# A change to a kernel

A Trainium2 kernel in raw Bass. Each change is traced through the code before it is run; then its result is given, and at the end why.

## The inputs

From the reference program:

~~~python
D_MODEL = 1024
BATCH = 1
SEQ = 512
DEPTH = 2
DEC_BATCH = 8
DEC_SEQ = 1
PAST_LEN = 1024
PAGE_SIZE = 128
N_HEADS = 16
HEAD_DIM = 64
KV_HEADS_A = 4
KV_HEADS_B = 2
G_A = N_HEADS // KV_HEADS_A
G_B = N_HEADS // KV_HEADS_B
IDX_HEADS = 8
IDX_DIM = 64
TOPK_MAX = 256
WINDOW = 128
Q_BLOCK = 128
N_BUCKETS = 32
MAX_DISTANCE = 128
D_FF = 4 * D_MODEL
ALPHA = (2 * DEPTH) ** 0.25
BETA = (8 * DEPTH) ** -0.25
N_A_LAYERS = (DEPTH + 1) // 2
N_B_LAYERS = DEPTH // 2
LN_EPS = 1e-5
NEG = -1e30
ATTN_SCALE = HEAD_DIM ** -0.5
IDX_SCALE = IDX_HEADS ** -0.5 * IDX_DIM ** -0.5
A_SIZES = [N_HEADS * HEAD_DIM, KV_HEADS_A * HEAD_DIM, KV_HEADS_A * HEAD_DIM, IDX_HEADS * IDX_DIM, IDX_DIM, IDX_HEADS]
A_IN = sum(A_SIZES)
A_SPLIT_POINTS = [int(c) for c in np.cumsum(A_SIZES)[:-1]]
B_SIZES = [N_HEADS * HEAD_DIM, KV_HEADS_B * HEAD_DIM, KV_HEADS_B * HEAD_DIM]
B_IN = sum(B_SIZES)
B_SPLIT_POINTS = [int(c) for c in np.cumsum(B_SIZES)[:-1]]
~~~

The reference program's inputs, by name, type and shape:

~~~text
x_prompt: float32 [1, 512, 1024]
x_sample: float32 [8, 1, 1024]
cache_k: float32 [1, 80, 128, 4, 64]
cache_v: float32 [1, 80, 128, 4, 64]
cache_idx_k: float32 [1, 80, 128, 64]
state_win_k: float32 [1, 8, 128, 2, 64]
state_win_v: float32 [1, 8, 128, 2, 64]
page_table: int32 [8, 8]
rel_bias_table: float32 [32, 16]
a_w_in: float32 [1, 1024, 2120]
a_w_out: float32 [1, 1024, 1024]
a_idx_ln_g: float32 [1, 64]
a_idx_ln_b: float32 [1, 64]
b_w_in: float32 [1, 1024, 1280]
b_w_out: float32 [1, 1024, 1024]
b_sink: float32 [1, 16]
ln1_g: float32 [2, 1024]
ln1_b: float32 [2, 1024]
ln2_g: float32 [2, 1024]
ln2_b: float32 [2, 1024]
mlp_w1: float32 [2, 1024, 4096]
mlp_w2: float32 [2, 4096, 1024]
~~~

## The kernel

This version passes the check below. Parts that the changes do not touch are left out, as marked.

~~~python
from contextlib import ExitStack
import math
import numpy as np
import concourse.bass as bass
from concourse import mybir
F32 = mybir.dt.float32
F32R = mybir.dt.float32r
I32 = mybir.dt.int32
ALU = mybir.AluOpType
ACT = mybir.ActivationFunctionType
AXX = mybir.AxisListType.X
P = 128
D = 1024
KT = D // P
# ... lines 15 to 33 left out
A_IN, A_OUT, MLP0, B_IN, B_OUT, MLP1, U_END = 0, 14, 22, 86, 96, 104, 168
CHUNKS = 4
SKEW = 768
POOL_LO = (8, 16)
LO_SKIP = POOL_LO[1] - POOL_LO[0]
# ... lines 39 to 56 left out
A11, A12, S4, A22, S3, S1, S2 = range(7)
BANK = {A12: 0, S4: 1, A22: 2, S3: 3, S1: 4, S2: 5, A11: 6}
HOME = (4, 0, 5, 1, 6, 2, 7, 3)
class Sevens:
# ... lines 61 to 66 left out
    def products(self, p, block):
        order = (S4, A11, S3, S1, S2) if p == 0 else (A11, S4, S3, S1, S2)
        return 5 * self.pair(p) + order.index(block) + 1
    def splits(self, p, block):
        return 4 * self.pair(p) + {A11: 1, S4: 2, S3: 3, S1: 4, S2: 4}[block]
# ... lines 72 to 150 left out
def program(nc, io):
    with ExitStack() as ctx:
# ... lines 153 to 195 left out
        WHI = place("WHI", [P, 2, KT, P], F32R)
        WLO = place("WLO", [P, 2, KT, P], F32R)
# ... lines 198 to 201 left out
        WRAW = place("WRAW", [P, 3, KT, P], at=words[0])
# ... lines 203 to 271 left out
        slot_hi = (WHI[:, 0], WHI[:, 1], WQ[:, 0], WK[:, 0],
                   WBT[:, 0:KT, 0:P], WBT[:, 0:KT, P:2 * P])
        slot_lo = (WLO[:, 0], WLO[:, 1], WQ[:, 1], WK[:, 1],
# ... lines 275 to 287 left out
        raw_in = [sem("raw_in0"), sem("raw_in1")]
# ... lines 289 to 300 left out
        hi_done = sem("hi_done")
        lo_pool, lo_dve = sem("lo_pool"), sem("lo_dve")
# ... lines 303 to 340 left out
        blk_hi, blk_lo, s_sum, prod = sem("blk_hi"), sem("blk_lo"), sem("s_sum"), sem("prod")
# ... lines 342 to 344 left out
        def wait_product(eng, sv, p, block):
            if block in (A12, A22):
# ... lines 347 to 384 left out
        def load_values(eng, q, numbers):
            eng.wait_ge(unit_done, A_OUT)
# ... lines 387 to 400 left out
        def _(sp):
            def load_unit(u, slot):
                sp.dma_start(WRAW[:, slot, :, :].rearrange("p k m -> p (k m)"),
# ... lines 404 to 432 left out
            with sp.Fori(1, POOL_LO[0] // 2) as i:
                for s in range(2):
                    early(i, s)
            early(POOL_LO[0] // 2, 0)
# ... lines 437 to 442 left out
            early(POOL_LO[0] // 2, 1)
# ... lines 444 to 449 left out
            for u in range(POOL_LO[0] + 2, POOL_LO[1]):
                sp.wait_ge(lo_pool, u - 1 - POOL_LO[0])
                load_unit(u, u % 2)
                some = late[2 * (u - POOL_LO[0] - 2):][:2]
# ... lines 454 to 460 left out
            sp.wait_ge(lo_pool, LO_SKIP)
            for s in range(2):
                load_unit(POOL_LO[1] + s, s)
# ... lines 464 to 472 left out
            with sp.Fori(POOL_LO[1] // 2 + 1, B_IN // 2 + 4) as i:
# ... lines 474 to 494 left out
                for q in range(4):
                    sp.wait_ge(x_odd, 24 + 4 * g + q + 1)
                    k, c = slice(2 * q, 2 * q + 2), slice(TG * g, TG * g + TG)
                    sp.dma_start(io["yT"][:, k, c], X32[:, k, c]).then_inc(outs, 16)
            sp.wait_ge(outs, 16 * (9 + 8))
        @block.gpsimd
        def _(pool):
            nc.gpsimd.memset(NAT[:, 4, :], 0.0).then_inc(z_nat, 1)
            nc.gpsimd.memset(QB[:], 0.0).then_inc(z_qb, 1)
            pool.wait_ge(pt_in, 16)
            for half in range(2):
                for c in range(4 - half * IDX_SP):
                    for pg in range(NPG):
                        load_index_page(pool, half, c, pg, idx_in)
            def low_part(u, slot):
                pool.wait_ge(hi_done, u + 1)
                nc.gpsimd.tensor_tensor(WLO[:, slot], WRAW[:, slot], WHI[:, slot].bitcast(F32),
                                        ALU.subtract).then_inc(lo_pool, 1)
            for n in (6, 7):
                for pg in range(NPG):
                    load_page(pool, n, pg)
            numbers = page_numbers(pool, 1, V_HALF + V_LATE)
            pool.wait_ge(ds_mm, 3)
            nc.gpsimd.memset(QB[:], 0.0).then_inc(z_qb, 1)
            for pg in range(4):
                load_page(pool, 3, pg)
            for u in range(POOL_LO[0], A_OUT):
                low_part(u, u % 2)
                if u < POOL_LO[0] + 4:
# ... lines 524 to 531 stand in the diff
                                        CST[:, C_WIN:C_WIN + 2 * P], ALU.add
                                        ).then_inc(bwin, 1)
        @block.tensor
        def _(pe):
            def unit(u, slot, hi, lo, waits=None, apart=False):
                w_hi, w_lo = (RNH, RNL) if apart else (WHI, WLO)
                for k in range(KT):
                    if waits and k in waits:
                        waits[k]()
                    for w, parts in ((w_hi, (hi, lo)), (w_lo, (hi,))):
                        tile = w[:, S1 + k // 4, k % 4, :] if apart else w[:, slot, k, :]
                        for x in parts:
                            for g in range(2):
                                mm = pe.matmul(PS[:, 2 * slot + g, 0:TG], tile,
                                               x[:, k, TG * g:TG * g + TG],
                                               start=(k == 0 and w is w_hi and x is hi),
                                               stop=(k == KT - 1 and w is w_lo))
                    if u == A_OUT - 1 and k == KT // 2 - 1:
                        mm.then_inc(x_used, 1)
                mm.then_inc(unit_done, 1)
            def wait_kv(n):
                pl = KV_PLACE[n]
                by_sp, by_pool, by_act = kv_wait(n)
                if by_sp:
                    pe.wait_ge(kv_sp[pl], by_sp)
                if by_pool:
                    pe.wait_ge(kv_pool[pl], by_pool)
                if by_act:
                    pe.wait_ge(kv_act[pl], by_act)
            def wait_lo(u):
                if u < POOL_LO[0]:
                    pe.wait_ge(lo_dve, u + 1)
                elif u < POOL_LO[1]:
                    pe.wait_ge(lo_pool, u + 1 - POOL_LO[0])
# ... lines 566 to 576 left out
            def first_mean(n, ev):
                pe.wait_ge(ev_dve, ev + 1)
# ... lines 579 to 582 left out
            def stats(n, g, ev):
                pe.wait_ge(sqs_done, 9 * n + (6, 9)[g])
                if g == 0:
                    pe.wait_ge(q_ev, 4 * n + 4)
                else:
                    pe.wait_ge(ev_dve, ev + 8)
                c = slice(TG * g, TG * g + TG)
                pe.matmul(PS[:, 4 * g, 0:TG], ones, YS[:, c], start=True, stop=False)
                pe.matmul(PS[:, 4 * g + 1, 0:TG], ones, SQS[:, c], start=True, stop=False)
                pe.matmul(PS[:, 4 * g, 0:TG], ones, YA[:, KT - 1, c], start=False, stop=True)
                pe.wait_ge(sq_done, 12 * n + (8, 12)[g])
                pe.matmul(PS[:, 4 * g + 1, 0:TG], ones, SQQ[:, 1, :], start=False, stop=True
                          ).then_inc(stat_mm, 1)
            def last_units(n, b, hi, lo, ev, waits=None, first=None):
                if first:
                    first()
                for j in range(1 if first else 0, 4):
                    wait_lo(b + j)
                    if ev + j > 1:
                        pe.wait_ge(ev_dve, ev + j - 1)
                    unit(None, j % 2, hi, lo,
                         waits if j == 0 else {2: lambda: first_mean(n, ev)} if j == 1 else None)
                for j in range(4):
                    wait_lo(b + 4 + j)
                    pe.wait_ge(ev_dve, ev + 3 + j // 2)
                    for k in range(KT):
                        part(j, LAST_SLOTS[j], k, 0, hi, lo, half_done)
                for j in range(4):
                    for k in range(KT):
                        if j == 0 and k == 6:
                            stats(n, 0, ev)
                        part(4 + j, LAST_SLOTS[j], k, 1, hi, lo, unit_done)
            def first_quad(n, u, ev):
                def x_there(g, q):
                    pe.wait_ge(x_lo, 8 * n + 4 * g + q + 2)
                def lower_half(q, js):
                    for j in js:
                        if q == 0:
                            wait_lo(u + j)
                        for k in (2 * q, 2 * q + 1):
                            part(j, FIRST_SLOTS[j], k, 0, XH, XL)
                x_there(0, 0)
# ... lines 625 to 633 stand in the diff
                for js, qs in ((range(4), (0, 1)), (range(2), (2, 3)), (range(2, 4), (2, 3))):
                    for q in qs:
                        x_there(1, q)
                        for j in js:
                            for k in (2 * q, 2 * q + 1):
                                part(4 + j, FIRST_SLOTS[j], k, 1, XH, XL, unit_done)
            def mlp(n, base, ev_base):
                hbase = 0 if base == MLP0 else 32
                def two(j, apart=False):
                    for s in range(2):
                        pe.wait_ge(lo_dve, j + (s + base + 1 - LO_SKIP))
                        pe.wait_ge(ev_dve, j + (s + ev_base - 1))
                        unit(None, s, XH, XL, apart=apart and s == 1)
                def first_half(c, i0):
                    if c < SEVEN:
                        if i0 < 3:
                            with pe.Fori(i0, 3) as i:
                                two(c * 16 + i * 2)
                        two(c * 16 + 6, apart=True)
                    else:
                        with pe.Fori(i0, 4) as i:
                            two(c * 16 + i * 2)
                def hidden_there(c):
                    waits = {k: (lambda k=k: pe.wait_ge(hl_done, c * 8 + (hbase + k + 1)))
                             for k in (5, 6, 7)}
                    waits[0] = lambda: pe.wait_ge(hl_done, c * 8 + (hbase + 5))
                    return waits
                layer = hbase // 32
                def sevens(c):
                    sv = Sevens(base, layer, c)
                    ev = ev_base + 16 * c
                    lower, upper = slice(0, TG), slice(TG, TOK)
                    operand = {A11: (HH[:, 0:4, lower], HL[:, 0:4, lower]),
                               S1: (HH[:, 0:4, upper], HL[:, 0:4, upper]),
                               A12: (HH[:, 4:8, lower], HL[:, 4:8, lower]),
                               S4: (HH[:, 4:8, upper], HL[:, 4:8, upper]),
                               S3: (HHX[:, 0], HLX[:, 0]), S2: (HHX[:, 1], HLX[:, 1]),
                               A22: (HHX[:, 2], HLX[:, 2])}
                    def weights_there(p, block):
                        if block in (A12, A22):
# ... lines 674 to 676 left out
                    def bank_there(p, block):
                        q = sv.pair(p)
                        if block in (A12, S4):
                            pe.wait_ge(ev_dve, ev + 7 + 2 * p)
                        elif block in (A22, S3):
                            pe.wait_ge(ev_dve, ev + 8 + 2 * p)
                        elif block == A11 and p == 0:
                            pe.wait_ge(ev_dve, ev + 7)
# ... lines 685 to 688 left out
                    def hidden_block(p, block, k):
# ... lines 690 to 693 left out
                        elif block in (A12, S4):
# ... lines 695 to 697 left out
                    def product(p, block, ks):
# ... lines 699 to 709 left out
                        if ks[-1] == 3:
                            mm.then_inc(unit_done if block in (A12, A22) else prod, 1)
                    whole, three, last = (0, 1, 2, 3), (0, 1, 2), (3,)
                    product(0, A11, three)
                    product(0, A12, whole)
                    product(0, S4, whole)
# ... lines 716 to 738 left out
            def prompt_attention(tn, ktile, vtile, between=None, masked=False, ahead=None):
                n0 = tn.n0
                def logits(i):
# ... lines 742 to 744 left out
                    if tn.by_pair:
                        pe.wait_ge(ev_act, A_OUT + 4 + p)
# ... lines 747 to 958 left out
            last_units(0, A_OUT, XH, XL, 0)
# ... lines 960 to 965 left out
            def input_tiles(j):
# ... lines 967 to 973 left out
                if k0 == 0:
                    wait_lo(B_IN + l)
                    pe.wait_ge(ev_act, A_OUT + l if l > 4 else A_OUT + 2)
                for k in range(k0, k0 + 4):
                    for w, parts in ((WHI, (XH, XL)), (WLO, (XH,))):
                        for x in parts:
                            for g in range(2):
                                mm = pe.matmul(PS[:, g, 0:TG], w[:, l % 2, k, :],
                                               x[:, k, TG * g:TG * g + TG],
                                               start=(k == 0 and w is WHI and x is XH),
                                               stop=(k == KT - 1 and w is WLO))
# ... lines 985 to 1026 left out
            stats(3, 1, 136)
        @block.scalar
        def _(act):
            def high_part(u, slot, static=True):
# ... lines 1031 to 1034 left out
                nc.scalar.activation(WHI[:, slot], WRAW[:, slot], ACT.Copy).then_inc(hi_done, 1)
            def banks(slot):
                return PS[:, 2 * slot:2 * slot + 2, 0:TG]
            def mlp(n, base, ev_base, nxt):
# ... lines 1039 to 1042 left out
                def rectify(c, m, amid=None, after_high=None):
# ... lines 1044 to 1052 left out
                    if amid:
                        amid()
# ... lines 1055 to 1058 left out
                def hidden_sevens(c, j, amid=None, late=None, after_high=None):
                    g, m = SEVEN * layer + c, HOME[j]
                    rectify(c, j, amid, after_high)
# ... lines 1062 to 1078 left out
                def last_of_eight(u):
                    act.wait_ge(raw_in[u % 2], 16 * (u // 2 + 1))
                    nc.scalar.activation(RNH[:, S1:S2 + 1].rearrange("p s k m -> p (s k) m"),
                                         WRAW[:, u % 2], ACT.Copy).then_inc(hi_done, 1)
# ... lines 1083 to 1085 left out
                def block_high(sv, p, block):
                    q, at = sv.pair(p), sv.slot(p, block)
                    if p and block != A11:
                        wait_product(act, sv, p - 1, {A12: A22, S1: S2}.get(block, block))
                    elif p > 1:
                        wait_product(act, sv, p - 2, A11)
                    if block == A11:
                        raw_there(sv, p, A11)
                        nc.scalar.activation(RNH[:, at], WRAW[:, 0, 0:4], ACT.Copy
                                             ).then_inc(blk_hi, 1)
                    elif block == A12:
                        raw_there(sv, p, A12)
                        raw_there(sv, p, A22)
                        nc.scalar.activation(RNH[:, A12:A22 + 1:A22 - A12], WRAW[:, 0:2, 4:8],
                                             ACT.Copy).then_inc(hi_done, 2)
                    elif block == S1:
                        act.wait_ge(s_sum, 3 * q + 2)
                        nc.scalar.activation(RNH[:, S1:S2 + 1], SRAW[:], ACT.Copy
                                             ).then_inc(blk_hi, 1)
                    else:
                        act.wait_ge(s_sum, 3 * q + (1 if block == S3 else 3))
                        nc.scalar.activation(RNH[:, at],
                                             WRAW[:, 2, 0:4] if block == S3 else WRAW[:, 2, 4:8],
                                             ACT.Copy).then_inc(blk_hi, 1)
# ... lines 1110 to 1120 left out
                                             ).then_inc(hh_done, 1)
                    def high_odd(m):
                        act.wait_ge(t_one, pair + HOME[m] + 1)
                        nc.scalar.activation(HH[:, HOME[m], :].rearrange("p (g t) -> p g t", g=2),
                                             HRAW[:, 0:2, :], ACT.Copy).then_inc(hh_done, 1)
                    def high_extra(m):
                        act.wait_ge(t_raw, pair + HOME[m] + 1)
                        nc.scalar.activation(HHX[:, :, HOME[m], :], TRAW[:], ACT.Copy
                                             ).then_inc(ht_done, 1)
                    relu(0)
                    start_sums(0, 0)
                    relu(1)
                    high_even(0)
                    start_sums(0, 2)
                    high_odd(1)
                    start_sums(0, 4)
                    relu(2)
                    start_sums(0, 6)
                    relu(3)
                    start_sums(1, 0, 2)
                    high_even(2)
                    start_sums(1, 4, 6)
                    high_extra(1)
                    high_odd(3)
                    return lambda: high_extra(3)
                for c in range(SEVEN):
                    sv = Sevens(base, layer, c)
                    amid, late = {}, {}
# ... lines 1149 to 1158 stand in the diff
                                      after_high if j == 4 else None)
                    for p in range(1, 4):
                        for block in (A11, A12, S4, S3, S1):
                            block_high(sv, p, block)
                    next_unit(base + 16 * c + 16)
                    next_unit(base + 16 * c + 17)
                for m in range(8):
                    hidden(SEVEN, m)
                    if m == 0 and layer == 0:
                        act.dma_start(BT[:, :, 256:512], bskew[:, :, 127 + 256:127 + 512]
                                      ).then_inc(bt_back, 16)
                act.wait_ge(comb, 7 * layer + 7)
                last_units(n + 1, base + 56, ev_base + 56, nxt)
            def last_units(n, b, ev, nxt):
                last = nxt == U_END
                def high(u, slot):
                    act.wait_ge(raw_in[u % 2], 16 * (u // 2 + 1))
                    nc.scalar.activation(slot_hi[slot], WRAW[:, u % 2], ACT.Copy
                                         ).then_inc(hi_done, 1)
                def square(out, src):
                    nc.scalar.activation(out, src, ACT.Square).then_inc(sq_done, 1)
                def square_half(g, j):
                    if g == 0:
                        act.wait_ge(q_ev, 4 * n + j + 1)
                        if j >= 2:
                            act.wait_ge(sqs_done, 9 * n + 2 + j)
                    else:
                        act.wait_ge(ev_dve, ev + 5 + j)
                        if j >= 2:
                            act.wait_ge(sqs_done, 9 * n + 5 + j)
                    square(SQQ[:, j % 2, :], YA[:, 4 + j, TG * g:TG * g + TG])
# ... lines 1190 to 1232 left out
                square(SQS[:], YA[:, 0, :])
                act.wait_ge(ev_dve, ev + 2)
                square(SQA[:], YA[:, 1, :])
                high(b + 5, 3)
                act.wait_ge(unit_done, b + 3)
                high(b + 6, 0)
                act.wait_ge(ev_dve, ev + 3)
                square(SQB[:], YA[:, 2, :])
                act.wait_ge(unit_done, b + 4)
                high(b + 7, 1)
                act.wait_ge(ev_dve, ev + 4)
                act.wait_ge(sqs_done, 9 * n + 1)
                square(SQA[:], YA[:, 3, :])
                if not last:
                    high(nxt, 4)
                square_half(0, 0)
                if not last:
                    high(nxt + 1, 5)
                for j in range(1, 4):
                    square_half(0, j)
                delta_square(0)
                root(0)
                if not last:
                    act.wait_ge(unit_done, b + 5)
                    high(nxt + 2, 2)
                odd(0, 0)
                x_high(0, 0)
                odd(0, 1)
# ... lines 1261 to 1271 stand in the diff
                odd(0, 3)
                x_high(0, 3)
                root(1)
                if not last:
                    act.wait_ge(unit_done, b + 8)
                    high(nxt + 4, 0)
                    high(nxt + 5, 1)
                for q in range(4):
                    odd(1, q)
                    x_high(1, q)
            def prompt_attention(tn, sink, between=None, evict=None, split=None):
                n0 = tn.n0
                def exps(i):
                    t, p, pairs, lo, hi = tn.steps[i]
                    act.wait_ge(smx, n0 + i + 1)
                    for j, (e, g, at) in enumerate(tn.heads_at(i)):
                        x = tn.pb[i % 3][:, at:at + (hi - lo) * P]
                        ins = nc.scalar.activation(x, x, ACT.Exp, bias=NMX[:, i % 3, j:j + 1],
                                                   accum_out=SM[:, i % 3, j:j + 1])
                    if sink:
                        x = SKE[:, i % 3, 0:2 * pairs]
                        ins = nc.scalar.activation(x, x, ACT.Exp)
                    ins.then_inc(pexp, 1)
                def turned(i):
                    t, p, pairs, lo, hi = tn.steps[i]
                    w = pairs * (hi - lo) * P
                    act.wait_ge(pt_mm, n0 + i + 1)
                    if i >= 2:
# ... lines 1300 to 1360 left out
            for u in range(STATIC_UNITS):
# ... lines 1362 to 1379 left out
                if u == A_OUT - 1:
                    load_first_values(act, 2, numbers)
                act.wait_ge(unit_done, u + 1)
                if u + 2 < A_OUT:
# ... lines 1384 to 1431 left out
            def sample_a(i):
# ... lines 1433 to 1439 left out
                if i in (14, 15):
                    high_part(A_OUT + i - 14, i - 14)
# ... lines 1442 to 1455 left out
            last_units(0, A_OUT, 0, MLP0)
# ... lines 1457 to 1498 left out
        def _(dve):
# ... lines 1500 to 1505 left out
            def low_part(u, slot):
                if isinstance(u, int):
                    dve.wait_ge(hi_done, u + 1)
                V.tensor_tensor(WLO[:, slot], WRAW[:, slot], WHI[:, slot].bitcast(F32),
                                ALU.subtract).then_inc(lo_dve, 1)
            def banks(slot):
                return PS[:, 2 * slot:2 * slot + 2, 0:TG]
            def mlp(n, base, ev_base, nxt):
# ... lines 1514 to 1523 left out
                def hidden_low(c, j, src):
                    m = j if c == SEVEN else HOME[j]
                    dve.wait_ge(hh_done, sq0 + 8 * c + j + 1)
                    V.tensor_tensor(HL[:, m, :].rearrange("p (g t) -> p g t", g=2), src,
                                    HH[:, m, :].bitcast(F32).rearrange("p (g t) -> p g t", g=2),
                                    ALU.subtract).then_inc(hl_done, 1)
                def next_low(c, m):
                    if m < 5 and not (c == 0 and m < 4) or c == SEVEN:
                        low_part(base + 16 * c + m + 2, m % 2)
                s32 = S32[:].rearrange("p (g t) -> p g t", g=2)
                def hidden_sevens(c, j, amid=None):
                    g, m = SEVEN * layer + c, HOME[j]
                    done = ev_base + 16 * c + j + 1
                    if m >= 4:
# ... lines 1538 to 1540 left out
                        if amid:
                            amid()
# ... lines 1543 to 1552 left out
                    if amid:
                        amid()
                    extra_low(c, m)
                def odd_difference():
                    V.tensor_tensor(HRAW[:, 1, :], HRAW[:, 2, :], HRAW[:, 0, :], ALU.subtract
                                    ).then_inc(t_one, 1)
                def odd_sums():
                    after(V.tensor_tensor(TRAW[:, 0, :], HRAW[:, 2, :], S32[:, halves[1]],
                                          ALU.subtract))
                    after(V.tensor_tensor(TRAW[:, 1, :], HRAW[:, 0, :], TRAW[:, 0, :],
                                          ALU.subtract))
                    V.tensor_tensor(TRAW[:, 2, :], S32[:, halves[0]], TRAW[:, 1, :],
                                    ALU.subtract).then_inc(t_raw, 1)
                def extra_low(c, m):
# ... lines 1567 to 1570 left out
                    V.tensor_tensor(HLX[:, :, m, :], TRAW[:], HHX[:, :, m, :].bitcast(F32),
                                    ALU.subtract).then_inc(tl_done, 1)
# ... lines 1573 to 1601 left out
                def weight_sum(sv, p, block):
                    q = sv.pair(p)
                    a12, a22 = WRAW[:, 0, 4:8], WRAW[:, 1, 4:8]
                    if block == S3:
                        u = sv.unit(p, A22)
                        dve.wait_ge(raw_in[u % 2], 16 * (u // 2 + 1))
                        dve.wait_ge(raw_in[(u - 1) % 2], 16 * ((u - 1) // 2 + 1))
                        if q:
                            dve.wait_ge(blk_lo, 4 * q)
                        V.tensor_tensor(WRAW[:, 2, 0:4], WRAW[:, 1, 0:4], WRAW[:, 0, 0:4],
                                        ALU.subtract).then_inc(s_sum, 1)
                    elif block == S1:
                        dve.wait_ge(s_sum, 3 * q + 1)
                        V.tensor_tensor(SRAW[:].rearrange("p s k m -> p s (k m)"),
                                        WRAW[:, 1:3, 0:4].rearrange("p s k m -> p s (k m)"),
                                        a22.rearrange("p (o k) m -> p o (k m)", o=1).broadcast_to(
                                            [P, 2, 4 * P]), ALU.add).then_inc(s_sum, 1)
                    else:
                        dve.wait_ge(s_sum, 3 * q + 2)
                        V.tensor_tensor(WRAW[:, 2, 4:8], a12, SRAW[:, 1], ALU.subtract
                                        ).then_inc(s_sum, 1)
                def block_low(sv, p, block):
                    at = sv.slot(p, block)
                    if block == A12:
                        both = slice(A12, A22 + 1, A22 - A12)
                        dve.wait_ge(hi_done, sv.unit(p, A22) + 1)
                        V.tensor_tensor(RNL[:, both], WRAW[:, 0:2, 4:8], RNH[:, both].bitcast(F32),
                                        ALU.subtract).then_inc(lo_dve, 2)
                        return
                    dve.wait_ge(blk_hi, sv.splits(p, block))
                    if block == S1:
                        at, src = slice(S1, S2 + 1), SRAW[:]
                    else:
                        src = {A11: WRAW[:, 0, 0:4], S4: WRAW[:, 2, 4:8], S3: WRAW[:, 2, 0:4]}[block]
                    V.tensor_tensor(RNL[:, at], src, RNH[:, at].bitcast(F32), ALU.subtract
                                    ).then_inc(blk_lo, 1)
                def take(sv, p, block):
                    last = {A12: S4, A22: S3, S1: S2}.get(block, block)
                    wait_product(dve, sv, p, block)
                    wait_product(dve, sv, p, last)
                    src = PS[:, BANK[block]:BANK[last] + 1, 0:TG]
                    if block in (A12, A22):
                        to = YA[:, 2 * p + (block == A22), :].rearrange("p (g t) -> p g t", g=2)
                    else:
                        to = SUM1[:, p:p + 1, :] if block == A11 else SUM56[:, p]
                    if sv.c == 0 and block in (A11, S1):
                        ins = V.tensor_copy(to, src)
                    else:
                        ins = V.tensor_tensor(to, to, src, ALU.add)
                    ins.then_inc(ev_dve if block in (A12, A22) else acc, 1)
                for c in range(SEVEN):
                    sv = Sevens(base, layer, c)
                    def last_of_eight():
                        u = base + 16 * c + 7
                        dve.wait_ge(hi_done, u + 1)
                        both = slice(S1, S2 + 1)
                        V.tensor_tensor(RNL[:, both].rearrange("p s k m -> p (s k) m"),
                                        WRAW[:, u % 2],
                                        RNH[:, both].bitcast(F32).rearrange(
# ... lines 1661 to 1666 stand in the diff
                    for j in range(4 if c == 0 else 0, 8):
                        next_low(c, j)
                        if c == 0 and j == 5:
                            extra_low(0, 1)
                            after(V.tensor_tensor(YA[:, 1::2, halves[0]], YA[:, 1::2, halves[0]],
                                                  YA[:, 1::2, halves[1]], ALU.subtract))
                        if j == 6:
                            weight_sum(sv, 0, S3)
# ... lines 1675 to 1681 stand in the diff
                    for p in range(4):
                        more = p < 3
                        first = base + 16 * c + 16
                        if p == 0:
                            block_low(sv, 1, A11)
                            weight_sum(sv, 1, S3)
                            take(sv, 0, A12)
                            weight_sum(sv, 1, S1)
                            take(sv, 0, A11)
                            weight_sum(sv, 1, S4)
                        else:
                            take(sv, p, A11)
                            if more:
                                block_low(sv, p + 1, A11)
                                weight_sum(sv, p + 1, S3)
                                weight_sum(sv, p + 1, S1)
                            else:
                                low_part(first, 0)
                            take(sv, p, A12)
                            if more:
                                weight_sum(sv, p + 1, S4)
                            else:
                                low_part(first + 1, 1)
                        if more:
                            block_low(sv, p + 1, A12)
                        take(sv, p, A22)
                        if more:
                            block_low(sv, p + 1, S4)
                            block_low(sv, p + 1, S3)
                        take(sv, p, S1)
                        if more:
                            block_low(sv, p + 1, S1)
# ... lines 1714 to 1730 left out
            def last_units(n, b, ev, residual, nxt):
                last = nxt == U_END
                def low(u, slot):
                    dve.wait_ge(hi_done, u + 1)
                    V.tensor_tensor(slot_lo[slot], WRAW[:, u % 2], slot_hi[slot].bitcast(F32),
                                    ALU.subtract).then_inc(lo_dve, 1)
                def halves(ap):
                    return ap.rearrange("p (g t) -> p g t", g=2)
                def shift(k0, k1):
                    y = YA[:, k0:k1, :]
                    mp = MP[:].rearrange("p (o t) -> p o t", o=1).broadcast_to([P, k1 - k0, TOK])
                    if residual:
                        ins = V.scalar_tensor_tensor(out=y, in0=X32[:, k0:k1, :],
                                                     scalar=float(ALPHA), in1=mp,
                                                     op0=ALU.mult, op1=ALU.subtract)
                    else:
                        ins = V.tensor_tensor(y, y, mp, ALU.subtract)
# ... lines 1748 to 1753 left out
                def half_tile(g, j):
                    dve.wait_ge(half_done if g == 0 else unit_done,
                                4 * n + j + 1 if g == 0 else b + 5 + j)
                    ya = YA[:, 4 + j, TG * g:TG * g + TG]
                    if g == 0 and j == 0:
                        dve.wait_ge(pre_done, 4 * n + 4)
                    V.tensor_tensor(ya, ya, PS[:, 4 * g + j, 0:TG], ALU.add
                                    ).then_inc(ev_dve if g else q_ev, 1)
# ... lines 1762 to 1773 left out
                def half_y(g, j):
                    dve.wait_ge(ev_dve if g else q_ev, ev + 5 + j if g else 4 * n + j + 1)
                    add_y(4 + j, slice(TG * g, TG * g + TG))
                def half_square(g, j):
                    add_square(SQQ[:, j % 2, :], slice(TG * g, TG * g + TG), (5, 9)[g] + j)
                def variance(g):
                    c = slice(TG * g, TG * g + TG)
                    dve.wait_ge(dsq, 2 * n + g + 1)
                    V.tensor_tensor(RSTD[:, c], PS[:, 4 * g + 1, 0:TG], SQA[:, c], ALU.subtract
                                    ).then_inc(var_d, 1)
                def centre(g, q):
# ... lines 1785 to 1788 left out
                    V.tensor_tensor(y, y, d, ALU.subtract).then_inc(dev, 1)
# ... lines 1790 to 1809 left out
                def x_low(g, q):
# ... lines 1811 to 1815 left out
                    V.tensor_tensor(XL[:, k, c], X32[:, k, c], XH[:, k, c].bitcast(F32),
                                    ALU.subtract).then_inc(x_lo, 1)
# ... lines 1818 to 1830 left out
                dve.wait_ge(ev_dve, ev + 1)
                V.tensor_tensor(YA[:, 0, :], YA[:, 0, :], MP[:], ALU.subtract
# ... lines 1833 to 1838 left out
                dve.wait_ge(ev_dve, ev + 2)
# ... lines 1840 to 1847 left out
                dve.wait_ge(ev_dve, ev + 3)
# ... lines 1849 to 1853 left out
                dve.wait_ge(ev_dve, ev + 4)
                add_y(3, whole)
                half_tile(0, 0)
                add_square(SQA[:], whole, 4)
                if not last:
                    low(nxt, 4)
                half_tile(0, 1)
                half_y(0, 0)
                half_square(0, 0)
                if not last:
                    low(nxt + 1, 5)
                half_y(0, 1)
                half_square(0, 1)
                half_tile(0, 2)
                half_y(0, 2)
                half_square(0, 2)
                half_tile(0, 3)
                variance(0)
                centre(0, 0)
                inverse(0)
                norm(0, 0)
                even(0, 0)
                centre(0, 1)
                norm(0, 1)
                x_low(0, 0)
                even(0, 1)
                if not last:
                    low(nxt + 2, 2)
                half_tile(1, 0)
                half_tile(1, 1)
                x_low(0, 1)
                half_y(1, 0)
# ... lines 1886 to 1897 stand in the diff
                centre(0, 3)
                norm(0, 3)
                x_low(0, 2)
                even(0, 3)
                variance(1)
                centre(1, 0)
                x_low(0, 3)
                inverse(1)
                norm(1, 0)
                even(1, 0)
                for q in range(1, 4):
                    centre(1, q)
                    norm(1, q)
                    x_low(1, q - 1)
                    even(1, q)
                if not last:
                    low(nxt + 4, 0)
                x_low(1, 3)
                if not last:
                    low(nxt + 5, 1)
            def prompt_attention(tn, sink, between=None, split=None):
                n0 = tn.n0
                def softmax_in(i):
                    t, p, pairs, lo, hi = tn.steps[i]
                    w = (hi - lo) * P
                    dve.wait_ge(qk_mm, n0 + i + 1)
                    if i >= 3:
                        dve.wait_ge(pt_mm, n0 + i - 2)
# ... lines 1926 to 1941 left out
                    if sink:
# ... lines 1943 to 1945 left out
                        V.tensor_tensor(SKE[:, i % 3, 0:2 * pairs].rearrange(
                            "p (e j) -> p e j", e=2), sk, mx2, ALU.subtract)
# ... lines 1948 to 1970 left out
                def out_low(i):
# ... lines 1972 to 1974 left out
                    V.tensor_tensor(tn.out_lo[:, m, c], PS[:, 6 + i % 2, 0:pairs * P].rearrange(
                        "p (g q) -> p g q", q=P), tn.out_hi[:, m, c].bitcast(F32), ALU.subtract
# ... lines 1977 to 2002 left out
            V.tensor_tensor(XL[:], X32[:], XH[:].bitcast(F32), ALU.subtract).then_inc(x_lo, 1)
            for u in range(2):
                low_part(u, u)
# ... lines 2006 to 2026 left out
            after(V.tensor_tensor(z, NAT[:, :, 0:HD], over_d(KMV[:, :, 0]), ALU.subtract))
# ... lines 2028 to 2052 left out
            for u in range(2, 6):
                low_part(u, u % 2)
            def to_mask(sc, mask):
                return V.tensor_scalar(mask, sc, -2.0e38, NEG, ALU.is_gt, ALU.mult)
            for n, (t, h) in enumerate(items):
                if n == 8:
                    low_part(6, 0)
# ... lines 2060 to 2098 left out
            low_part(7, 1)
# ... lines 2100 to 2154 left out
                return ins
            dve.wait_ge(ev_act, 10)
            queries(0, 4).then_inc(qb_ready, 1)
            dve.wait_ge(ev_act, A_OUT - 1)
            queries(4, 7)
            dve.wait_ge(ev_act, A_OUT)
            queries(7, 8).then_inc(qb_ready, 1)
            prompt_rounds(5)
            def sample_max(n, logits, sink):
                dve.wait_ge(dl_mm, n)
                if n == 1:
                    after(V.tensor_tensor_reduce(out=PD[:], in0=logits, in1=MSK[:], scale=1.0,
                                                 scalar=TAKEN, op0=ALU.add, op1=ALU.max,
                                                 accum_out=DST[:, 0:1]))
                else:
                    after(V.tensor_reduce(DST[:, 0:1], logits, AXX, ALU.max))
                if sink:
                    after(V.tensor_tensor(DST[:, 0:1], DST[:, 0:1], SND[:], ALU.max))
                V.tensor_scalar(DST[:, 1:2], DST[:, 0:1], -1.0, None, ALU.mult).then_inc(d_mx, 1)
            def sample_normalise(n, probs, sink):
                dve.wait_ge(d_exp, n)
                if sink:
                    after(V.tensor_tensor(DST[:, 2:3], DST[:, 2:3], DST[:, 3:4], ALU.add))
                after(V.reciprocal(DST[:, 2:3], DST[:, 2:3]))
                V.tensor_scalar(probs, probs, DST[:, 2:3], None, ALU.mult).then_inc(d_p, 1)
            sample_max(1, PSF[:, 2048:2048 + 1025], False)
            prompt_rounds(1)
            sample_normalise(1, PD[:], False)
# ... lines 2183 to 2188 stand in the diff
                    prompt_halves(2 if 6 <= i < 12 else 1)
                if i == 1:
                    dve.wait_ge(do_hi, 1)
                    for gp in range(2):
                        for e in range(2):
                            r = slice(HD * e, HD * e + HD)
                            src = PS[r, 7, :].rearrange("p (q g s y) -> p g y q s", q=2, g=2,
                                                        s=4)
                            m, h = slice(4 * gp, 4 * gp + 4), 8 * gp + 4 * e
                            def turned(ap):
                                return ap.rearrange("p m (q s) -> p m q s", q=2)
                            ins = V.tensor_tensor(turned(XL[r, m, SEQ:TOK]),
                                                  src[:, gp, h:h + 4, :, :],
                                                  turned(XH[r, m, SEQ:TOK].bitcast(F32)),
                                                  ALU.subtract)
                    ins.then_inc(do_lo, 1)
            prompt_attention(turns_a, False, sample_a)
            last_units(0, A_OUT, 0, True, MLP0)
            mlp(1, MLP0, 8, B_IN)
            dve.wait_ge(bwin, NH)
            def next_low(j):
                if j % 2 == 0 and j <= 10 or j == 17:
                    low_part(B_IN + 5 + min(j, 12) // 2, (min(j, 12) // 2 + 1) % 2)
            qbv = QBB[:].rearrange("p (b x) -> p b x", x=144)
            def sample_b(i):
                if i == 2:
                    V.memset(QBB[:], 0.0).then_inc(z_qb, 1)
                if i == 4:
# ... lines 2217 to 2219 left out
                if i == 9:
                    dve.wait_ge(ev_act, A_OUT + 10)
# ... lines 2222 to 2231 left out
                if i == 15:
                    dve.wait_ge(do_hi, 2)
                    for e in range(2):
                        r = slice(HD * e, HD * e + HD)
                        src = PS[r, 1, P:2 * P].rearrange("p (b j) -> p j b", b=DB)
                        ins = V.tensor_tensor(HL[r, :, SEQ:TOK], src[:, 8 * e:8 * e + 8, :],
                                              HH[r, :, SEQ:TOK].bitcast(F32), ALU.subtract)
# ... lines 2239 to 2324 left out
~~~

## The check

Each version is built for the chip and then run in the instruction-level simulator with its race detector on. The run must end, and the outputs must be finite and agree with the reference within bounds. A version can fail by a data race, a semaphore race, a deadlock, NaN or inf, wrong values, a read of memory that it has not written, or a refusal by the build. The simulator fills memory that was never written with NaN and refuses most reads of bytes that still belong to an earlier tile. The race detector takes semaphore waits and drains, with what follows from them, as order. Queue order serves between TensorE's matmuls and transposes, except in the row-tile case below; on another engine it does not order a compute instruction's write after an earlier compute instruction's read, whatever the distance. It also counts as data races, when nothing orders them, two engines on one PSUM bank and 32-partition quadrant, reads included; two matmuls from different row tiles of one tiling mode into one bank and quadrant; and two Pool instructions in which different Q7 cores both read or both write the same 16 partitions, the cores being counted from each operand's start partition. A wait on an engine's compute instruction covers its earlier compute instructions. Most reads of SBUF or PSUM bytes last written under another tensor's name are refused, padding included.

## Change 1, to the kernel above

~~~diff
--- before.py
+++ after.py
@@ -524,8 +524,6 @@
                     load_page(pool, 3, 4 + u - POOL_LO[0])
             load_first_values(pool, 1, numbers)
             load_values(pool, 1, numbers)
-            for u in range(A_OUT, POOL_LO[1]):
-                low_part(u, u % 2)
             pool.wait_ge(bt_back, 16)
             for h in range(NH):
                 nc.gpsimd.tensor_tensor(BT[:, h, 256:512], BT[:, h, 256:512],
@@ -625,9 +623,9 @@
                 lower_half(0, (0, 1, 2))
                 x_there(0, 1)
                 lower_half(1, (0, 1, 2))
+                stats(n, 1, ev)
                 lower_half(0, (3,))
                 lower_half(1, (3,))
-                stats(n, 1, ev)
                 for q in (2, 3):
                     x_there(0, q)
                     lower_half(q, range(4))
@@ -1149,10 +1147,10 @@
                     after_high = first_tiles() if c == 0 else None
                     amid[4] = lambda: last_of_eight(base + 16 * c + 7)
                     late[5] = lambda: block_high(sv, 0, A11)
+                    amid[6] = lambda: block_high(sv, 0, A12)
                     amid[7] = lambda: block_high(sv, 0, S1)
                     for j in range(4 if c == 0 else 0, 8):
                         if j == 7:
-                            block_high(sv, 0, A12)
                             block_high(sv, 0, S4)
                             block_high(sv, 0, S3)
                         hidden_sevens(c, j, amid.get(j), late.get(j),
@@ -1261,11 +1259,11 @@
                 x_high(0, 1)
                 square_half(1, 0)
                 square_half(1, 1)
+                square_half(1, 2)
+                square_half(1, 3)
                 if not last:
                     act.wait_ge(unit_done, b + 6)
                     high(nxt + 3, 3)
-                square_half(1, 2)
-                square_half(1, 3)
                 odd(0, 2)
                 x_high(0, 2)
                 delta_square(1)
@@ -1661,6 +1659,7 @@
                                             "p s k m -> p (s k) m"),
                                         ALU.subtract).then_inc(lo_dve, 1)
                     amid = {4: last_of_eight, 5: lambda: block_low(sv, 0, A11),
+                            6: lambda: block_low(sv, 0, A12),
                             7: lambda: block_low(sv, 0, S1)}
                     if c == 0:
                         first_tiles()
@@ -1675,7 +1674,6 @@
                             weight_sum(sv, 0, S1)
                         if j == 7:
                             weight_sum(sv, 0, S4)
-                            block_low(sv, 0, A12)
                             block_low(sv, 0, S4)
                             block_low(sv, 0, S3)
                         hidden_sevens(c, j, amid.get(j))
@@ -1886,12 +1884,12 @@
                 half_square(1, 0)
                 half_y(1, 1)
                 half_square(1, 1)
+                half_tile(1, 2)
+                half_y(1, 2)
+                half_tile(1, 3)
+                half_square(1, 2)
                 if not last:
                     low(nxt + 3, 3)
-                half_tile(1, 2)
-                half_y(1, 2)
-                half_square(1, 2)
-                half_tile(1, 3)
                 centre(0, 2)
                 norm(0, 2)
                 even(0, 2)
@@ -2183,6 +2181,12 @@
             dve.wait_ge(d_p, 1)
             V.tensor_scalar(DG[:], ident, PD[:, 1024:1025], None, ALU.mult).then_inc(dg_done, 1)
             def sample_a(i):
+                if i in (14, 15):
+                    u = A_OUT + i - 14
+                    dve.wait_ge(lo_pool, A_OUT - POOL_LO[0])
+                    dve.wait_ge(hi_done, u + 1)
+                    V.tensor_tensor(WLO[:, u % 2], WRAW[:, u % 2], WHI[:, u % 2].bitcast(F32),
+                                    ALU.subtract).then_inc(lo_pool, 1)
                 if i == -1:
                     prompt_rounds(7)
                 elif i >= 2:
~~~

### Trace

1. Hunks in order.
 - Pool drops `low_part` for units 14 and 15 (WLO, `lo_pool`).
 - PE moves `stats(n, 1, ev)` ahead of column 3 of `lower_half` (banks 4, 5 against bank 3).
 - ACT moves `block_high(sv, 0, A12)` from before j=7 to `amid[6]` (RNH blocks 1 and 3, `hi_done` +2).
 - ACT runs `square_half(1, 2)` and `(1, 3)` before `high(nxt + 3, 3)`.
 - DVE gets `block_low(sv, 0, A12)` at amid 6 (RNL, `lo_dve` +2) and loses it at j=7.
 - DVE puts `half_tile(1, 2)`, `half_y(1, 2)`, `half_tile(1, 3)`, `half_square(1, 2)` before `low(nxt + 3, 3)`.
 - DVE `sample_a` gains the low parts of units 14 and 15, incrementing `lo_pool`.

2. Do two engines on `lo_pool` race? Pool now gives units 8..13, values 1..6. DVE first waits `lo_pool` 6, then gives 7 and 8. SP's waits in its u loop are 1..6, then `LO_SKIP` = 8; PE wants 7 and 8 for units 14 and 15. Each value has one source, so the added `dve.wait_ge(lo_pool, A_OUT - POOL_LO[0])` closes this.

3. Is WLO free at unit 14? Slot 0 was last read by unit 12. ACT waits `unit_done` through u=13 in its static loop before `high_part(14, 0)`, and DVE waits `hi_done` 15. That chain orders the reads before the write. WRAW slot 0 is reloaded with unit 16 only after `lo_pool` 8, which covers both DVE reads. The operands are SBUF tiles of the shape DVE's own `low_part` uses.

4. Can DVE at i=14 block ACT's own i=14? ACT issues `high_part(A_OUT + i - 14, i - 14)` in its `sample_a`. Its placement relative to `exps` is left out, so no cycle can be shown. Pool's lost waits on `hi_done` 15 and 16 precede only its `bt_back` work, which has its own much later wait.

5. Final normalisation, second half. DVE: tile 2 gives `ev_dve` ev+7, then `half_y(1, 2)`, then tile 3 gives ev+8, then `half_square(1, 2)` gives `sqs_done` 9n+9. ACT square 2 needs ev+7 and 9n+7; square 3 needs ev+8 and 9n+8. Those 9n+7 and 9n+8 come from `half_square(1, 0)` and `(1, 1)`, both earlier. ACT then reaches `high(nxt + 3, 3)`, for which DVE waits afterwards. No cycle appears.

6. PE `stats(n, 1, ev)` waits 9n+9, ev+8 and `sq_done` 12n+12. None needs column 3. Its ev+8 still covers the YS add of `half_y(1, 2)`, issued before tile 3. Banks 4 and 5 were evacuated by then.

7. Early A12, ACT side. For layer 0, c=0: base 22, A12 and A22 are units 30 and 31, WRAW slots 0 and 1. `last_of_eight` gives unit 29 at j=4, so `hi_done` stays in unit order. DVE waits `hi_done` 32 for RNL, which suits.

8. What else did the DVE position guarantee? `block_low` A12 increments `lo_dve` by 2, from 22 to 24. Previously the order was `weight_sum(sv, 0, S4)`, then `block_low(sv, 0, A12)`. Now j=6 runs sums S3 and S1, then the A12 low part inside `hidden_sevens(c, 6)`. Only at j=7 does `weight_sum(sv, 0, S4)` run, reading `a12`, which is `WRAW[:, 0, 4:8]`.

9. Who overwrites that slot? SP loads unit 32 into WRAW slot 0. The body of `with sp.Fori(POOL_LO[1] // 2 + 1, B_IN // 2 + 4) as i` is left out. Yet it is one loop over i=9..51, ordinary units and block pairs alike. The release matching printed counts is `lo_dve` at 32-1-8 = 23, met once A12's +2 lands. `s_sum` advances three per block pair only and does not follow i through ordinary units.

10. Does some other order protect the S4 read? Its wait is only `s_sum` 3q+2, which points backward. For pairs 1, 2 and 3 the code keeps `weight_sum(sv, p + 1, S4)` ahead of `block_low(sv, p + 1, A12)`, so the release covers the read there. For pair 0 the `lo_dve` increment now precedes the read. The DMA write of unit 32 and the DVE read of unit 30's upper half are unordered. The other pair 0 readers of slots 0 and 1 on DVE, the A11 low part and sums S3 and S1, stay before the increment.

11. Weighing: the `lo_pool` handover and the statistics moves close. The premature release of WRAW slot 0 recurs in every seven-product chunk, starting at c=0 of the first MLP. The remaining doubt is the unseen SP wait. The forecast is a data race on `WRAW[:, 0, 4:8]` between SP's load and DVE's S4 sum.

Verdict before the run: it fails with a data race (chance of passing: 13 in 100).

### Result

The version failed with a data race.

~~~text
RaceCondition: Single-core race (core 0)
WRITE(WRAW_83) without proper synchronization with prior op READ(WRAW_83) which is DVE instruction #604, but this WRITE is only synchronized with DVE instructions through #602. The current op is SDMA packets on HWDGE queue of SP (qSPDynamicHW) engines 0,1,2,3,4,5,6,7,8,9,10,11,12,13,14,15 (#141 on engine 0).
Prior Instruction I-14382 : DVE TensorTensor wait:S[s_sum]>=2 out=[dt.float32@WRAW_83_set+2560:[[3072, 128], [1, 512]]] in=[dt.float32@WRAW_83_set+512:[[3072, 128], [1, 512]], dt.float32@SRAW_115_set+512:[[1024, 128], [1, 512]]] op=AluOpType.subtract  update:S[s_sum]++1
Current Instruction I-1227 :  SP DMACopy out=[dt.float32@WRAW_83_set:[[3072, 128], [1, 1024]], R64[SP_bcreg0_lo:SP_bcreg0_hi]] in=[dt.float32@wall_set:R[SP_tmp_1225][[1024, 128], [1, 1024]], R64[SP_bcreg0_lo:SP_bcreg0_hi]] queue=qSPDynamicHW mode=Copy oob_is_err=True cce_op=AluOpType.bypass single_packet=False ant_dge_precooked=True  update:S[raw_in0]+=16
  Fil
~~~

## Trying a fix

Steps 8 to 10 found it: DVE #604 is pair 0's `weight_sum(sv, 0, S4)` (`s_sum` >= 2, offset 512), behind the early A12 increment; SP's load is covered only through #602. The S4 read must precede that increment, keeping A12 early. Later pairs already do so.

~~~diff
--- before.py
+++ after.py
@@ -1673,6 +1673,6 @@
                             weight_sum(sv, 0, S3)
                             weight_sum(sv, 0, S1)
+                            weight_sum(sv, 0, S4)
                         if j == 7:
-                            weight_sum(sv, 0, S4)
                             block_low(sv, 0, S4)
                             block_low(sv, 0, S3)
~~~

Every pair 0 read of WRAW slots 0 and 1 now precedes the A12 low part's `lo_dve` increment of 2. `s_sum` keeps its order and totals, and S3's `blk_lo` wait still frees WRAW slot 2 for the earlier S4 write. The added wait, `s_sum` 3q+2, points backward, so no cycle appears. Left-out waits, buffers sharing space, and later stages that the first race hid keep some doubt. Chance of passing: 82 in 100.

The patched version passed the check.

The patched version passed, so with the S4 sum issued earlier the release follows its readers and no second fault showed; it was not run on a chip. The patch cures the fault and keeps every hunk of the change. What it costs is position: the S4 sum now stands ahead of `hidden_sevens(c, 6)` on DVE. No hunk was tested alone, so none is proven separately.

## Why change 1 failed

The rule, from the message and the code, is that a load into a slot must be ordered after every earlier read of it; where one increment is the release that gives this order, it must cover the last reader. In the passing kernel the S4 sum stood before the A12 low part at j=7, so the low part's `.then_inc(lo_dve, 2)` covered that read too. SP's own wait is in left-out lines.

A chip would be exposed as well: the Trainium skill's architecture page calls unsynchronised access to the same memory a real hazard, and S4 could be formed from unit 32's weights. Actual corruption is not run.

The trace in hindsight. The forecast was right. Steps 8 to 10 decided it, naming the reader, the overwriting unit 32 and the early `lo_dve` increment.

Step 9 is false in "one loop over i=9..51": `POOL_LO[1] // 2 + 1` is 9 and `B_IN // 2 + 4` is 86 // 2 + 4 = 47, so i runs 9..46. The finding does not depend on it.

Step 9 also inferred SP's wait from left-out lines; the message confirms only that the load was synchronised up to an instruction before the read. Steps 3 and 4 rested partly on left-out lines. The patched version keeps the `lo_pool` handover and the reordered statistics, so the simulator accepts both.

To carry over. When a block whose semaphore increment releases a DMA buffer moves earlier, list every reader of that buffer, on any engine, and check that each is still ordered before the increment, or that another wait orders the load after it.
